# A change to a kernel

A Trainium2 kernel in Tile for eight cores. Each change is traced through the code before it is run; then its result is given, and at the end why.

## The inputs

From the reference program:

~~~python
D_MODEL = 1024
BATCH = 1
SEQ = 256
DEPTH = 1
DEC_BATCH = 1
DEC_SEQ = 2048
PAST_LEN = 256
GRID_W = 64
CONV_DIM = 512
CONV_WIDTH = 31
N_HEADS = 8
QK_NOPE = 64
QK_ROPE = 32
V_DIM = 64
Q_LORA = 256
KV_LORA = 128
N_EXPERTS = 16
EXPERT_FF = 512
EC_FACTOR = 2
ROPE_BASE = 10000.0
Q_BLOCK = 128
EPS = 1e-6
IN_SIZES = (2 * CONV_DIM, Q_LORA, KV_LORA, QK_ROPE, 2 * D_MODEL)
IN_COLS = sum(IN_SIZES)
IN_SPLITS = tuple(int(s) for s in np.cumsum(IN_SIZES)[:-1])
kernel_name = 'hybrid_conformer_mla_ec_moe_diffusion_step'
~~~

The reference program's inputs, by name, type and shape, before any split over the cores:

~~~text
x_prompt: bfloat16 [1, 256, 1024]
x_sample: bfloat16 [1, 2048, 1024]
cache_ckv: bfloat16 [1, 1, 256, 128]
cache_kpe: bfloat16 [1, 1, 256, 32]
c: bfloat16 [1, 1024]
c_ctx: bfloat16 [1024]
w_ada: bfloat16 [1, 1024, 6144]
b_ada: bfloat16 [1, 6144]
norm1: bfloat16 [1, 1024]
w_in: bfloat16 [1, 1024, 3488]
conv_dw: bfloat16 [1, 31, 512]
conv_dw_b: bfloat16 [1, 512]
conv_ln_g: bfloat16 [1, 512]
conv_ln_b: bfloat16 [1, 512]
w_conv_out: bfloat16 [1, 512, 1024]
q_norm: bfloat16 [1, 256]
w_qb: bfloat16 [1, 256, 768]
kv_norm: bfloat16 [1, 128]
w_kvb: bfloat16 [1, 128, 1024]
w_o_mla: bfloat16 [1, 512, 1024]
w_out: bfloat16 [1, 1024, 1024]
norm2: bfloat16 [1, 1024]
w_router: bfloat16 [1, 1024, 16]
w_e_gate: bfloat16 [1, 16, 1024, 512]
w_e_up: bfloat16 [1, 16, 1024, 512]
w_e_down: bfloat16 [1, 16, 512, 1024]
final_norm: bfloat16 [1024]
~~~

## The kernel

This version passes the check below. Parts that the changes do not touch are left out, as marked.

~~~python
import numpy as np
import ml_dtypes
import concourse.bass as bass
from concourse.libnrt import PhysicalAddress
from concourse.replica_groups import get_dma_mask_from_physical, logical_to_physical_core_id
from concourse import mybir
F32 = mybir.dt.float32
F32R = mybir.dt.float32r
F16 = mybir.dt.float16
BF16 = mybir.dt.bfloat16
I32 = mybir.dt.int32
U32 = mybir.dt.uint32
AF = mybir.ActivationFunctionType
OP = mybir.AluOpType
AX = mybir.AxisListType
ALL = ("core_a", "core_b", "hbm")
GROUPS = [list(range(8))]
EPS = 1e-6
def input_shard_spec():
    return {
        "w_ada": (None, None, ALL),
        "b_ada": (None, ALL),
        "w_qb": (None, None, ALL),
        "w_kvb": (None, None, ALL),
        "w_e_gate": (None, ALL, None, None),
        "w_e_up": (None, ALL, None, None),
        "w_e_down": (None, ALL, None, None),
    }
def _tables():
    n, half = 2048, 16
    rows = n // 64
    r = np.repeat(np.arange(rows), 64).astype(np.float32)
    c = np.tile(np.arange(64), rows).astype(np.float32)
    fr = (10000.0 ** (-np.arange(0, half, 2, dtype=np.float32) / half)).astype(np.float32)
    ar, ac = r[:, None] * fr, c[:, None] * fr
    cos = np.concatenate([np.cos(ar), np.cos(ar), np.cos(ac), np.cos(ac)], 1).astype(np.float32)
    sin = np.concatenate([-np.sin(ar), np.sin(ar), -np.sin(ac), np.sin(ac)], 1).astype(np.float32)
    tok = np.concatenate([cos, sin], 1)
    return tok, np.ascontiguousarray(tok.T)
def kernel(tc, ins, outs, dbg=None):
    nc = tc.nc
    P = 128
# ... lines 43 to 66 left out
    NR = 4
# ... lines 68 to 71 left out
    caps = np.tile(np.array([256.0, 32.0], np.float32), (128, 1))
# ... lines 73 to 80 left out
    x_s, x_p = ins["x_sample"], ins["x_prompt"]
    pid = nc.partition_id()
    left = (pid + 7) % 8
    right = (pid + 1) % 8
    import contextlib
    es = contextlib.ExitStack()
    with es:
        const = es.enter_context(tc.tile_pool(name="const", bufs=1))
        dram = es.enter_context(tc.tile_pool(name="dram", bufs=1, space=bass.MemoryType.DRAM))
        ps = es.enter_context(tc.tile_pool(name="ps", bufs=4, space=bass.MemoryType.PSUM))
        wk = es.enter_context(tc.tile_pool(name="wk", bufs=2))
        arena = es.enter_context(tc.tile_pool(name="arena", bufs=1))
        def A(shape, dt, off, name):
            return arena.tile(shape, dt, name=name, offset=off)
        R2, R3, R4, R5, R6, R7, R8, R9, R10 = 55808, 88064, 103936, 112128, 122304, 135456, 144672, 149792, 157984
        def mmt(shape=None, dt=F32):
            return ps.tile(shape or [P, 512], dt, tag="mm", bufs=4, name="mmt")
        def dump(name, ap, eng=None):
            if dbg is not None and name in dbg:
                (eng or nc.sync).dma_start(dbg[name], ap)
        V, S, G, T = nc.vector, nc.scalar, nc.gpsimd, nc.tensor
        id32 = const.tile([P, P], F32, name="id32")
        id16 = const.tile([P, P], F16, name="id16")
        idbf = const.tile([P, P], BF16, name="idbf")
        vrows = const.tile([64, P], BF16, name="vrows")
        V.memset(vrows[:], 0.0)
        xt = A([P, 3, 1024], BF16, R2, "xt")
        wada = A([P, 8, 768], BF16, R2 + 29568, "wada")
        winA = A([P, 8, 1440], BF16, 0, "winA")
        winG = A([P, 8, 2048], BF16, 23040, "winG")
# ... lines 111 to 121 left out
        dwr = const.tile([31, 512], BF16, name="dwr")
        nc.gpsimd.dma_start(dwr[:], ins["conv_dw"][0])
        for k in range(0, 8, 2):
            (nc.sync if k % 4 == 0 else nc.scalar).dma_start(wada[:, k:k + 2, :], wsrc[:, k:k + 2, :])
        nc.sync.dma_start(xt[0:128, 1, :], x_s[0, bass.ds(pid * 256 + 66, 128), :])
        nc.sync.dma_start(xt[62:128, 0, :], x_s[0, bass.ds(pid * 256, 66), :])
        nc.sync.dma_start(xt[0:62, 2, :], x_s[0, bass.ds(pid * 256 + 194, 62), :])
        nc.sync.dma_start(xt[30:62, 0, :], x_p[0, bass.ds(pid * 32, 32), :])
        nc.sync.dma_start(xt[0:15, 0, :], x_p[0, bass.ds(left * 32 + 17, 15), :])
        nc.sync.dma_start(xt[15:30, 0, :], x_p[0, bass.ds(right * 32, 15), :])
# ... lines 132 to 136 left out
        qkg = const.tile([P, 384], BF16, name="qkg")
        nc.sync.dma_start(qkg[:, 0:256], ins["q_norm"][0:1, :].broadcast_to([P, 256]))
        nc.sync.dma_start(qkg[:, 256:384], ins["kv_norm"][0:1, :].broadcast_to([P, 128]))
        rtok = const.tile([P, 3, 64], F32, name="rtok")
        nc.sync.dma_start(rtok[:, 1:3, :], c_tok[bass.ds(pid * 256, 256), :].rearrange("(a p) f -> p a f", p=P))
        V.memset(rtok[:, 0, 0:32], 1.0)
        V.memset(rtok[:, 0, 32:64], 0.0)
        mask = const.tile([P, 2], F32, name="mask")
        nc.sync.dma_start(mask[:], c_msk[bass.ds(pid, 1), :, :].rearrange("o p t -> (o p) t"))
        wkv = const.tile([P, 128], BF16, name="wkv")
        nc.sync.dma_start(wkv[:], ins["w_kvb"][0])
        wqr = const.tile([P, 2, 96], BF16, name="wqr")
        nc.sync.dma_start(wqr[:], ins["w_qb"][0].rearrange("(k p) c -> p k c", p=P))
        cck = const.tile([P, 2, 128], BF16, name="cck")
        nc.sync.dma_start(cck[:], ins["cache_ckv"][0, 0].rearrange("(a p) f -> p a f", p=P))
        ckp = const.tile([P, 2, 32], BF16, name="ckp")
# ... lines 153 to 156 left out
        nc.sync.dma_start(rfeat[64:128, :], c_feat[:, :])
        wco = A([P, 4, 1024], BF16, R4, "wco")
        for q4 in range(4):
            c0 = 1440 + q4 * 512
# ... lines 161 to 163 left out
        partS = dram.tile([2048, 1024], BF16, name="partS")
        partP = dram.tile([256, 1024], BF16, name="partP")
        zt = const.tile([P, 512], BF16, name="zt")
# ... lines 167 to 169 left out
        onesh = const.tile([P, P], F16, name="onesh")
        V.memset(onesh[:], 1.0 / 512)
        onesb = const.tile([P, P], BF16, name="onesb")
        V.memset(onesb[:], 1.0 / 512)
        epst = const.tile([P, 1], F32, name="epst")
        V.memset(epst[:], EPS)
        negh = const.tile([P, 4], F32, name="negh")
# ... lines 177 to 179 left out
        vc = const.tile([P, 64], F32, name="vc")
        V.tensor_copy(vc[:], pv[:, 0:64])
        sg = wk.tile([P, 16], F32, name="sg")
        S.activation(sg[:], vc[:, 0:16], AF.Tanh, scale=0.5)
        sl = wk.tile([P, 16], F32, name="sl")
        V.scalar_tensor_tensor(sl[:], sg[:], 1.0, vc[:, 0:16], OP.add, OP.mult)
        V.tensor_scalar(sl[:], sl[:], 0.5, None, OP.mult)
        st = const.tile([P, 8, 4], F16, name="st")
# ... lines 188 to 194 left out
        mtmp = wk.tile([P, 6, 4], F32, name="mtmp")
        V.tensor_copy(mtmp[:].rearrange("p a b -> p (a b)"), pm[:, 0:24])
        mloc = const.tile([P, 6, 2], F32, name="mloc")
        V.tensor_tensor(mloc[:], mtmp[:, :, 0:2], mtmp[:, :, 2:4], OP.add)
        V.tensor_tensor(mloc[:], mloc[:], vc[:, 24:30].unsqueeze(2).to_broadcast([P, 6, 2]), OP.add)
        mall = const.tile([P, 8, 12], F32, name="mall")
        with tc.collective(replica_groups=GROUPS, shared_outs=[mall[:]], sems=1) as cc:
            (recv,) = cc.sems
            inc = cc.remote_dma_broadcast_einops(mall[:], mloc[:].rearrange("p a b -> p (a b)"), remote_sem=recv, repeat="R p f -> S p R f")
            cc.wait_inc(recv, inc, acquire=[mall[:]])
        ss = const.tile([P, 4], F32, name="ss")
        V.memset(ss[:], 1.0)
        rs = const.tile([P, 4], F32, name="rs")
        xT = A([P, 8, 348], F32, R2 + 18432, "xT")
        xs = [None] * 3
        for t in (1, 0, 2):
            n = 128 if t < 2 else 92
            junk = wk.tile([P, 1024], BF16, name="junk", bufs=1)
# ... lines 213 to 215 left out
        for t in (1, 0, 2):
            n = 128 if t < 2 else 92
            xs[t] = A([P, 1024], F32, R2 + 6144 + t * 4096, f"xs{t}")
            V.tensor_scalar(xs[t][0:n, :], xt[0:n, t, :], rs[0:n, t:t + 1], None, OP.mult)
        for k in range(8):
# ... lines 221 to 226 left out
        a1 = const.tile([P, 8, 2], F32, name="a1")
# ... lines 228 to 231 left out
        for k in range(8):
            htmp = wk.tile([P, 288], F32, name="htmp")
# ... lines 234 to 242 left out
        TT = ((0, 32), (32, 128), (160, 128))
        kvout = const.tile([32, 160], BF16, name="kvout")
        qs = const.tile([P, 6], F32, name="qs")
        V.memset(qs[:], 1.0)
        qr = const.tile([P, 6], F32, name="qr")
        pqs = [ps.tile([P, 512], F32, tag=tg, bufs=2, name="pq") for tg in ("o", "o", "st")]
# ... lines 249 to 252 left out
        for t, (o, n) in enumerate(TT):
            pq = pqs[t]
            for k in range(8):
                T.matmul(pq[0:n, 0:416], hl[:, k, o:o + n], winA[:, k, 1024:1440], start=False, stop=(k == 7))
            qkv = A([P, 416], F32, R2 + 6144 + t * 1664, f"qkv{t}")
            V.tensor_copy(qkv[0:n, :], pq[0:n, 0:416])
            junk = wk.tile([P, 1024], BF16, name="junk", bufs=1)
# ... lines 260 to 262 left out
        for t, (o, n) in enumerate(TT):
# ... lines 264 to 266 left out
            qkv = qkvs[t]
            qn = A([P, 512], F32, R2 + 11136 + (t % 2) * 2048, f"qn{t}")
            V.tensor_scalar(qn[0:n, 0:256], qkv[0:n, 0:256], qr[0:n, 2 * t:2 * t + 1], float(96 ** -0.5), OP.mult, OP.mult)
            V.tensor_tensor(qn[0:n, 0:256], qn[0:n, 0:256], qkg[0:n, 0:256], OP.mult)
            V.scalar_tensor_tensor(qn[0:n, 256:384], qkv[0:n, 256:384], qr[0:n, 2 * t + 1:2 * t + 2], qkg[0:n, 256:384], OP.mult, OP.mult)
            kr = qkv[0:n, 384:416]
            ksw = wk.tile([P, 32], F32, name="ksw")
# ... lines 274 to 291 left out
            V.tensor_tensor(snd[96:128, 6, o:o + n], pt[0:32, 384:384 + n], snd[64:96, 6, o:o + n], OP.subtract)
        gat = A([P, 8, 7, 288], F16, R2, "gat")
        kvd = dram.tile([32, 8, 160], BF16, name="kvd")
        with tc.collective(replica_groups=GROUPS, shared_outs=[gat[:], kvd[:]], sems=2) as cc:
            s0, s1 = cc.sems
            inc = cc.remote_dma_broadcast_einops(gat[:].rearrange("p r a b -> p r (a b)"), snd[:].rearrange("p a b -> p (a b)"), remote_sem=s0, repeat="R p f -> S p R f")
            inc2 = cc.remote_dma_broadcast_einops(kvd[:], kvout[:], remote_sem=s1, repeat="R p f -> S p R f")
            cc.wait_inc(s0, inc, acquire=[gat[:]])
            cc.wait_inc(s1, inc2, acquire=[kvd[:]])
        pdw = mmt([P, 512], BF16)
        for ch in range(4):
            T.transpose(pdw[:, ch * 32:ch * 32 + 31], dwr[:, ch * 128:(ch + 1) * 128], idbf[0:31, 0:31])
        dwT = const.tile([P, 4, 32], BF16, name="dwT")
        V.tensor_scalar(dwT[:, :, 0:31], pdw[:, 0:128].rearrange("p (a b) -> p a b", a=4)[:, :, 0:31], 0.5, None, OP.mult)
        hgb = const.tile([P, 8], F32, name="hgb")
        V.tensor_scalar(hgb[:], vc[:, 34:42], 0.5, None, OP.mult)
        diags = []
        for ch in range(4):
            dg = A([P, 31, 128], BF16, (R3, R3 + 7936, R7, R3)[ch], f"diag{ch}")
            diags.append(dg)
            G.tensor_tensor(dg[:], idbf[:].unsqueeze(1).to_broadcast([P, 31, 128]), dwT[:, ch, 0:31].unsqueeze(2).to_broadcast([P, 31, 128]), OP.mult)
# ... lines 313 to 315 left out
        for ch in range(4):
# ... lines 317 to 319 left out
            sgb = wk.tile([P, 348], F32, name="sgb", bufs=1)
            S.activation(sgb[:], pb[:, 0:348], AF.Tanh, scale=0.5)
            pa = mmt()
            for k in range(8):
                T.matmul(pa[:, 0:348], winA[:, k, ch * 128:128 + ch * 128], hh[:, k, :], start=(k == 0), stop=(k == 7))
            for (src, n, dst) in ((30, 32, 15), (62, 256, 77), (0, 15, 0), (15, 15, 47), (318, 15, 62), (333, 15, 333)):
                V.scalar_tensor_tensor(vt[:, ch, dst:dst + n], sgb[:, src:src + n], 1.0, pa[:, src:src + n], OP.add, OP.mult)
        def conv_taps():
            for ch in range(4):
                pc = ps.tile([P, 512], F32, tag="o", bufs=2, name="pc")
                for tap in range(31):
                    T.matmul(pc[:, 0:318], diags[ch][:, tap, :], vt[:, ch, tap:tap + 318], start=(tap == 0), stop=(tap == 30))
                    if tap % 4 == 3:
                        yield
                S.activation(cv[:, ch, 0:32], pc[:, 0:32], AF.Identity, bias=vc[:, 30 + ch:31 + ch])
                S.activation(cv[:, ch, 32:288], pc[:, 62:318], AF.Identity, bias=vc[:, 30 + ch:31 + ch])
                V.tensor_copy(cvh[:, ch, :], cv[:, ch, :])
                yield
# ... lines 338 to 361 left out
        mrow = const.tile([P, 2, 48], F32, name="mrow")
        V.tensor_copy(mrow[:], mv.rearrange("p g w -> p w g"))
        t2 = wk.tile([P, 2, 8], F32, name="t2")
# ... lines 365 to 370 left out
        mr = const.tile([96, P], F32, name="mr")
        V.tensor_copy(mr[:], pr[0:96, 0:128])
        mr16 = const.tile([96, P], F16, name="mr16")
        V.tensor_copy(mr16[:], pr[0:96, 0:128])
        mdram = dram.tile([2, 48, P], F32, name="mdram")
        nc.sync.dma_start(mdram[:].rearrange("w g p -> (w g) p"), mr[:])
        mdram16 = dram.tile([2, 48, P], F16, name="mdram16")
        nc.sync.dma_start(mdram16[:].rearrange("w g p -> (w g) p"), mr16[:])
        wq = const.tile([P, 2, 128], BF16, name="wq")
# ... lines 380 to 382 left out
        KA = A([97, 2560], F32R, 0, "KA")
        QA = A([97, 2304], F32R, 10240, "QA")
        ckT = A([P, 256], BF16, 19456, "ckT")
        ckP = A([P, 2, 8, 32], F16, 19968, "ckP")
        VA = A([P, 20, 128], F16, R8, "VA")
# ... lines 388 to 390 left out
        id32r = const.tile([P, P], F32R, name="id32r")
        V.tensor_copy(id32r[:], id32[:])
        one1 = const.tile([P, 1], F32, name="one1")
# ... lines 394 to 405 left out
        def cpr(h, a=0, n=256):
            return ckP[:, h, :, :].rearrange("p a b -> p (a b)")[:, a:a + n]
        QS = QA[:, 0:2048].rearrange("p (b r t) -> p r b t", b=4, r=8)
# ... lines 409 to 424 left out
        def build_q(m):
# ... lines 426 to 433 left out
            if m < 4:
                for r in range(2):
                    (S.copy if r else V.tensor_copy)(QS[0:64, 2 * m + r, :, :], pq[0:64, r * 256:r * 256 + 256].rearrange("p (b t) -> p b t", b=4))
                qm = wk.tile([P, 512], F32, name="qm", bufs=1)
# ... lines 438 to 459 left out
        def gate(j):
            pg = mmt()
            for k in range(8):
                T.matmul(pg[:, 0:288], winG[:, k, j * 128:128 + j * 128], hh[:, k, 30:318], start=(k == 0), stop=(k == 7))
            S.activation((cg if j < 8 else ga)[:, j % 8, :], pg[:, 0:288], AF.Tanh, scale=0.5)
        def wco_unit(j):
            pg = mmt()
            for k in range(4):
                T.matmul(pg[:, 0:288], wco[:, k, j * 128:(j + 1) * 128], cs[:, k, :], start=(k == 0), stop=(k == 3))
            V.scalar_tensor_tensor(cg[:, j, :], cg[:, j, :], 1.0, pg[:, 0:288], OP.add, OP.mult)
# ... lines 470 to 482 left out
        def gates():
            for j in range(16):
                gate(j)
                yield
        def wcos():
            for j in range(8):
                wco_unit(j)
                yield
        def chain(*gens):
            for g in gens:
                yield from g
        def merge(*streams):
            live = [[g, n, 0] for g, n in streams]
            while live:
                st_ = min(live, key=lambda z: z[2] / z[1])
                try:
                    next(st_[0])
                    st_[2] += 1
                except StopIteration:
                    live.remove(st_)
        def view(t_, a, t):
            o, n = TT[t]
            return t_[:, a * o:a * o + a * n].rearrange("p (a f) -> p a f", a=a)
        def pass1(b):
            tiles = range(16, 18) if b == 4 else range(4 * b, 4 * b + 4)
            keysets = [(2304, 256)] if b == 4 else [(i * 512, 512 if i < 4 else 256) for i in range(5)]
            for z in tiles:
                mx = wk.tile([P, 5], F32, name="mx", bufs=3)
# ... lines 511 to 522 left out
        def pass2(b, odst):
            chunks = range(18, 20) if b == 4 else range(18)
            n = 256 if b == 4 else 512
            po = ps.tile([P, 512], F32, tag="o", bufs=2, name="po")
            pend = []
            def pv(last):
                ch, pe, first = pend.pop(0)
                T.matmul(po[:, 0:n], VA[:, ch, :], pe[:, 0:n], start=first, stop=last)
            for i, ch in enumerate(chunks):
                pS = ps.tile([P, 512], F32, tag="st", bufs=2, name="pS")
                T.matmul(pS[:, 0:n], KA[:, ch * 128:(ch + 1) * 128], QA[:, b * 512:b * 512 + n], start=True, stop=True)
                pe = wk.tile([P, 512], F16, name="pe", bufs=4)
# ... lines 535 to 542 left out
        def epilogue(b, n, po, odst):
            nq = n // 128
            srow = wk.tile([65, 512], F32, name="srow", bufs=1)
# ... lines 546 to 550 left out
            rc4 = wk.tile([P, 4], F32, name="rc4")
            V.reciprocal(rc4[:, 0:nq], pr_[:, 0:nq])
            rrep = wk.tile([P, 4, 64], F32R, name="rrep", bufs=1)
# ... lines 554 to 558 left out
            rc = wk.tile([64, 512], F32, name="rc", bufs=1)
# ... lines 560 to 562 left out
        def exchange_o(t):
            src, dst = view(osb, 8, t), view(oal, 8, t)
            with tc.collective(replica_groups=GROUPS, shared_outs=[dst], sems=1) as cc:
                (s0,) = cc.sems
                inc = cc.remote_dma_broadcast_einops(dst, src, remote_sem=s0, rearrange="R p S f -> S p R f")
                cc.wait_inc(s0, inc, acquire=[dst])
        def tail(t):
            o, n = TT[t]
# ... lines 571 to 575 left out
            for g in range(2):
                pa = mmt()
                for j in range(4):
                    for k in range(4):
                        T.matmul(pa[:, j * 128:j * 128 + n], wo[:, k, (4 * g + j) * 128:(4 * g + j + 1) * 128], o4[:, k, :], start=(k == 0), stop=(k == 3))
                aog = wk.tile([P, 4, 128], F32, name="aog", bufs=1)
                p3 = pa[:].rearrange("p (b c) -> p b c", b=4)[:, :, 0:n]
                V.scalar_tensor_tensor(aog[:, :, 0:n], ga[:, 4 * g:4 * g + 4, o:o + n], 1.0, p3, OP.add, OP.mult)
                V.tensor_tensor(mix[:, 4 * g:4 * g + 4, o:o + n], aog[:, :, 0:n], cg[:, 4 * g:4 * g + 4, o:o + n], OP.add)
                yield
            yield
            junk = wk.tile([P, 1024], BF16, name="junk", bufs=1)
# ... lines 588 to 608 left out
            h2b = wk.tile([P, 1024], BF16, name="h2b", tag="b2k")
# ... lines 610 to 618 left out
            lg = wk.tile([P, 16], F32, name="lg")
# ... lines 620 to 622 left out
            nm = wk.tile([P, 2], F32, name="nm")
            V.tensor_reduce(nm[0:n, 0:1], lg[0:n, :], AX.X, OP.max, negate=True)
            ex = wk.tile([P, 16], F32, name="ex")
# ... lines 626 to 628 left out
            ex3 = wk.tile([P, 16, 3], BF16, name="ex3")
# ... lines 630 to 639 left out
        def gather_h2(t):
            n = TT[t][1]
            dst = h2dP[:]
            with tc.collective(replica_groups=GROUPS, shared_outs=[dst], sems=1) as cc:
                (s0,) = cc.sems
                inc = cc.remote_dma_broadcast_einops(dst, h2d_in[t][:, :], remote_sem=s0, repeat="R t d -> S (R t) d")
                cc.wait_inc(s0, inc, acquire=[dst])
        def ov(t, b):
            return view(osb, 8, t) if t == 0 else view(osb, 8, t)[:, :, (b % 2) * 64:(b % 2) * 64 + 64]
        def run(g):
            for _ in g:
                pass
        def rest(t):
            yield from tail(t)
            if t == 0:
                gather_h2(t)
            yield
# ... lines 657 to 660 left out
        lp = es.enter_context(tc.tile_pool(name="lp", bufs=1))
        wo = A([P, 4, 1024], BF16, R2, "wo")
        nc.sync.dma_start(wo[:], ins["w_o_mla"][0].rearrange("(k p) c -> p k c", p=P))
        wout = A([P, 8, 1024], BF16, R2 + 8192, "wout")
        nc.sync.dma_start(wout[:], ins["w_out"][0].rearrange("(k p) c -> p k c", p=P))
        xm = A([P, 3, 1024], BF16, R2 + 24576, "xm")
        nc.sync.dma_start(xm[0:32, 0, :], x_p[0, bass.ds(pid * 32, 32), :])
        nc.sync.dma_start(xm[:, 1:3, :], x_s[0, bass.ds(pid * 256, 256), :].rearrange("(a p) f -> p a f", p=P))
        wr = lp.tile([P, 8, 16], BF16, name="wr")
        nc.sync.dma_start(wr[:], ins["w_router"][0].rearrange("(k p) c -> p k c", p=P))
        wr32 = lp.tile([P, 8, 16], F32, name="wr32")
        G.tensor_copy(wr32[:], wr[:])
        wrA = lp.tile([P, 2, 8, 16], F32, name="wrA")
        pcs = mmt()
        for w in range(2):
            G.tensor_tensor(wrA[:, w, :, :], wr32[:], mrow[:, w, 32:40].unsqueeze(2).to_broadcast([P, 8, 16]), OP.mult)
            for k in range(8):
                T.matmul(pcs[0:1, w * 16:w * 16 + 16], mrow[:, w, 24 + k:25 + k], wr32[:, k, :], start=(k == 0), stop=(k == 7))
        crow = lp.tile([1, 160], F32, name="crow")
        V.memset(crow[:, 32:160], 1.0)
        V.tensor_copy(crow[:, 0:32], pcs[0:1, 0:32])
        pcs2 = mmt()
        T.matmul(pcs2[:, 0:32], crow[:, 32:160], crow[:, 0:32], start=True, stop=True)
        cstT = lp.tile([P, 32], F32, name="cstT")
        V.tensor_copy(cstT[:], pcs2[:, 0:32])
        rowv = {}
        for (nm, g0, dt, off) in (("g1", 16, F16, R3 + 8192), ("A2", 32, F32, R9), ("B2", 24, F32, R3), ("g2", 40, F16, R9 + 8192)):
            for w in range(2):
                sz = 4096 if dt == F32 else 2048
                rt_ = A([P, 1024], dt, off + w * sz, f"{nm}{w}")
                rowv[nm, w] = rt_
                src = (mdram if dt == F32 else mdram16)[w:w + 1, g0:g0 + 8, :].rearrange("w g p -> w (g p)")
                nc.sync.dma_start(rt_[:], src.broadcast_to([P, 1024]))
        triT = lp.tile([P, 384], BF16, name="triT")
        nc.sync.dma_start(triT[:], c_tri[:, :])
        selT = lp.tile([P, 256], F32, name="selT")
        nc.sync.dma_start(selT[:], c_sel[:, :])
        bselT = lp.tile([6, 130], BF16, name="bselT")
        nc.sync.dma_start(bselT[:], c_bsel[:, :])
        pstT = lp.tile([P, NR], I32, name="pstT")
        nc.sync.dma_start(pstT[:], c_pst[:, :])
        capT = lp.tile([P, 2], F32, name="capT")
        nc.sync.dma_start(capT[:], c_caps[:, :])
        payT = lp.tile([P, 18, 2, 4], F16, name="payT")
        payS = lp.tile([P, 18, 2], F16, name="payS")
        nc.sync.dma_start(payS[:].rearrange("p a b -> p (a b)"), c_pay[:, :])
        for e in range(2):
            G.tensor_copy(payT[:, :, e, 0:2], payS[:])
        iot = lp.tile([P, 256], F16, name="iot")
        G.iota(iot[:], [[1, 256]], base=0, channel_multiplier=0, allow_small_or_imprecise_dtypes=True)
        Z = A([P, 18, 97], F16, R3 + 12288, "Z")
        G.memset(Z[:], 0.0)
        p1s = chain(pass1(4), pass1(0), pass1(1), pass1(2), pass1(3))
        def take(g, n):
            for _ in range(n):
                try:
                    next(g)
                except StopIteration:
                    return
                yield
        merge((chain(conv_norm(), gates(), wcos()), 29), (take(p1s, 36), 36))
        we = []
        def load_w(e, which):
            off = ((23040, 31232, 39424), (47616, 0, 8192))[e][which]
            nm = ("w_e_gate", "w_e_up", "w_e_down")[which]
            t_ = A([P, 8, 512] if which < 2 else [P, 4, 1024], BF16, off, f"we{e}{which}")
            if e == 1:
                G.tensor_copy(t_[0:6, 0, 0:1], af[:, 0, 0:1])
            nc.sync.dma_start(t_[:], ins[nm][0, e].rearrange("(k p) c -> p k c", p=P))
            return t_
        we.append([load_w(0, i) for i in range(3)])
        fnb = A([P, 1024], BF16, R4 + 28672, "fnb")
        nc.sync.dma_start(fnb[:], ins["final_norm"][:].unsqueeze(0).broadcast_to([P, 1024]))
        osb = A([64, 8 * 288], F16, R4 + 12288, "osb")
        oal = A([64, 8 * 288], F16, R4 + 16896, "oal")
        oap = A([P, 4 * 288], F16, R4 + 21504, "oap")
        mix = A([P, 8, 288], F16, R4 + 23808, "mix")
        x2 = A([P, 3, 1024], F32, R4, "x2")
        s2 = lp.tile([P, 6], F32, name="s2")
        V.memset(s2[:], 1.0)
        r2 = lp.tile([P, 4], F32, name="r2")
        h2d_in = [dram.tile([n, 1024], BF16, name=f"h2d_in{t}") for t, (o, n) in enumerate(TT)]
        h2dS = dram.tile([2048, 1024], BF16, name="h2dS")
        h2dP = dram.tile([256, 1024], BF16, name="h2dP")
        affT = lp.tile([48, 288], BF16, name="affT")
        epi = []
        def flush():
            yield
            while epi:
                yield from epi.pop(0)
        def ex_o(t):
            yield from flush()
            exchange_o(t)
            yield
        merge((pass2(4, ov(0, 4)), 3))
        merge((pass2(0, ov(1, 0)), 19), (take(p1s, 21), 21), (ex_o(0), 10))
        merge((pass2(1, ov(1, 1)), 19), (take(p1s, 21), 21), (flush(), 5))
        merge((pass2(2, ov(2, 2)), 19), (take(p1s, 99), 10), (chain(ex_o(1), rest(0)), 25))
        merge((pass2(3, ov(2, 3)), 19), (chain(flush(), rest(1)), 22))
        run(ex_o(2))
        run(tail(2))
        nc.sync.dma_start(outs[2][0, 0].rearrange("(r t) f -> t r f", r=8), kvd[:, :, 0:128])
        nc.sync.dma_start(outs[3][0, 0].rearrange("(r t) f -> t r f", r=8), kvd[:, :, 128:160])
        dump("x2", x2[:])
        af = A([6, 8, 288], BF16, R7 + 4608, "af")
        with tc.collective(replica_groups=GROUPS, shared_outs=[af[:], h2dS[0:1024, :], h2dS[1024:2048, :]], sems=3) as cc:
            i0 = cc.remote_dma_broadcast_einops(af[:], affT[:], remote_sem=cc.sems[0], rearrange="R (S a) f -> S a R f")
            cc.wait_inc(cc.sems[0], i0, acquire=[af[:]])
            for t in (1, 2):
                dst = h2dS[(t - 1) * 1024:t * 1024, :]
                i1 = cc.remote_dma_broadcast_einops(dst, h2d_in[t][:, :], remote_sem=cc.sems[t], repeat="R t d -> S (R t) d")
                cc.wait_inc(cc.sems[t], i1, acquire=[dst])
        we.append([load_w(1, i) for i in range(3)])
        afb = A([P, 8, 288], F32, R2, "afb")
        afh = A([P, 8, 288], BF16, R7, "afh")
        for r in range(8):
            pb = mmt()
            T.matmul(pb[:, 0:288], bselT[:, 0:128], af[:, r, :], start=True, stop=True)
            V.tensor_copy(afh[:, r, :], pb[:, 0:288].bitcast(BF16).rearrange("p (f two) -> p f two", two=2)[:, :, 1])
            S.copy(afb[:, r, :], pb[:, 0:288])
        pk = mmt()
        afp = lp.tile([6, 256], BF16, name="afp")
        G.tensor_copy(afp[:].rearrange("p (r t) -> p r t", r=8), af[:, :, 0:32])
        for ch in range(18):
            if ch < 16:
                src = af[:, ch // 2, 32 + (ch % 2) * 128:160 + (ch % 2) * 128]
            else:
                src = afp[:, (ch - 16) * 128:(ch - 15) * 128]
            T.matmul(pk[:, ch * 2:ch * 2 + 2], src, bselT[:, 128:130], start=True, stop=True)
        afk = lp.tile([P, 18, 2], F32, name="afk")
        V.tensor_copy(afk[:].rearrange("p a b -> p (a b)"), pk[:, 0:36])
        lo = lp.tile([P, 2], I32, name="lo")
        V.memset(lo[:], 0)
        cj = A([P, 8, 256], BF16, R2 + 25600, "cj")
        cjp = wk.tile([P, 8, 32], BF16, name="cjp", bufs=1)
        for i in range(NR):
            th = wk.tile([P, 2], I32, name="th")
            V.tensor_tensor(th[:], lo[:], pstT[:, i:i + 1].to_broadcast([P, 2]), OP.add)
            thf = th[:].bitcast(F32)
            cnt = wk.tile([P, 2], F32, name="cnt")
            src = afh if i < 2 else afb
            G.tensor_scalar(cjp[:], src[:, :, 0:32], thf[:, 1:2], None, OP.is_ge)
            V.tensor_scalar(cj[:], src[:, :, 32:288], thf[:, 0:1], None, OP.is_ge, OP.add, accum_out=cnt[:, 0:1])
            V.tensor_reduce(cnt[:, 1:2], cjp[:].rearrange("p a b -> p (a b)"), AX.X, OP.add)
            se = wk.tile([P, 2], BF16, name="se")
            V.tensor_tensor(se[:], cnt[:], capT[:], OP.is_ge)
            pn = mmt()
            T.matmul(pn[:, 0:2], triT[:, 256:384], se[:], start=True, stop=True)
            dl = wk.tile([P, 2], I32, name="dl")
            V.tensor_scalar(dl[:], pn[:, 0:2], float(1 << (24 - 6 * i)), None, OP.mult)
            V.tensor_tensor(lo[:], lo[:], dl[:], OP.add)
        pth = mmt()
        for e in range(2):
            T.matmul(pth[:, e * 2:e * 2 + 2], selT[:, e * 128:(e + 1) * 128], lo[:].bitcast(F32), start=True, stop=True)
        thr = lp.tile([P, 2, 2], F32, name="thr")
        V.tensor_copy(thr[:].rearrange("p a b -> p (a b)"), pth[:, 0:4])
        mk = lp.tile([P, 18, 2], BF16, name="mk")
        V.tensor_tensor(mk[:, 0:16, :], afk[:, 0:16, :], thr[:, :, 0].unsqueeze(1).to_broadcast([P, 16, 2]), OP.is_ge)
        V.tensor_tensor(mk[:, 16:18, :], afk[:, 16:18, :], thr[:, :, 1].unsqueeze(1).to_broadcast([P, 2, 2]), OP.is_ge)
        exc = lp.tile([P, 18, 2], BF16, name="exc")
        V.memset(exc[:], 0.0)
        ca = wk.tile([P, 16, 2], F32, name="ca")
        V.tensor_copy(ca[:], mk[:, 0:16, :])
        for sft in (1, 2, 4, 8):
            cb = wk.tile([P, 16, 2], F32, name="cb")
            V.tensor_copy(cb[:, 0:sft, :], ca[:, 0:sft, :])
            V.tensor_tensor(cb[:, sft:16, :], ca[:, sft:16, :], ca[:, 0:16 - sft, :], OP.add)
            ca = cb
        V.tensor_copy(exc[:, 1:16, :], ca[:, 0:15, :])
        V.tensor_copy(exc[:, 17, :], mk[:, 16, :])
        pp = mmt()
        T.matmul(pp[:, 0:36], triT[:, 0:128], mk[:].rearrange("p a b -> p (a b)"), start=True, stop=False)
        T.matmul(pp[:, 0:36], triT[:, 128:256], exc[:].rearrange("p a b -> p (a b)"), start=False, stop=True)
        pos = lp.tile([P, 18, 2], F32, name="pos")
        pf = pos[:].rearrange("p a b -> p (a b)")
        V.tensor_scalar(pf, pp[:, 0:36], 1.0, None, OP.add)
        V.tensor_tensor(pos[:], pos[:], mk[:], OP.mult)
        V.tensor_scalar(pf, pf, -1.0, None, OP.add)
        V.tensor_copy(payT[:, :, :, 2], afk[:])
        V.tensor_tensor(payT[:, :, :, 3], afk[:], payT[:, :, :, 2], OP.subtract)
        ix = lp.tile([P, 6, 4], F32, name="ix")
        V.memset(ix[:], 0.0)
        idx = lp.tile([P, 6], I32, name="idx")
        val = lp.tile([P, 6], F32, name="val")
        for e in range(2):
            pidx = mmt()
            oh = A([P, 16, 256], F16, R2 + 9216 + e * 8192, f"oh{e}")
            ohp = lp.tile([P, 2, 32], F16, name="ohp", tag=f"ohp{e}")
            for ch in range(16):
                V.tensor_scalar(oh[:, ch, :], iot[:], pos[:, ch, e:e + 1], None, OP.is_equal)
            for ch in range(2):
                V.tensor_scalar(ohp[:, ch, :], iot[:, 0:32], pos[:, 16 + ch, e:e + 1], None, OP.is_equal)
            for hf in range(2):
                for ch in range(16):
                    T.matmul(pidx[:, hf * 4:hf * 4 + 4], oh[:, ch, hf * 128:(hf + 1) * 128], payT[:, ch, e, :], start=(ch == 0), stop=(ch == 15))
            for ch in range(2):
                T.matmul(pidx[0:32, 8:12], ohp[:, ch, :], payT[:, 16 + ch, e, :], start=(ch == 0), stop=(ch == 1))
            V.tensor_copy(ix[:, 3 * e:3 * e + 2, :].rearrange("p a b -> p (a b)"), pidx[:, 0:8])
            V.tensor_copy(ix[0:32, 3 * e + 2, :], pidx[0:32, 8:12])
            c = slice(3 * e, 3 * e + 3)
            V.scalar_tensor_tensor(idx[:, c], ix[:, c, 0], 64.0, ix[:, c, 1], OP.mult, OP.add)
            V.tensor_tensor(val[:, c], ix[:, c, 2], ix[:, c, 3], OP.add)
        for e in range(2):
            wg_, wu_, wd_ = we[e]
            xgT = A([P, 8, 288], BF16, R7 + e * 4608, f"xgT{e}")
            groups = [(3 * e + 2, 32, 256), (3 * e, 128, 0), (3 * e + 1, 128, 128)]
            for (g, n, c0) in groups:
                xg = A([P, 1024], BF16, R4 + 12288 + g * 2048, f"xg{g}")
                nc.gpsimd.indirect_dma_start(out=xg[0:n, :], out_offset=None, in_=(h2dP if n == 32 else h2dS)[:], in_offset=bass.IndirectOffsetOnAxis(ap=idx[0:n, g:g + 1].bitcast(U32), axis=0))
                for hb in range(2):
                    px = mmt([P, 1024], BF16)
                    for b in range(4):
                        T.transpose(px[:, b * 128:b * 128 + n], xg[0:n, (hb * 4 + b) * 128:(hb * 4 + b + 1) * 128], idbf[0:n, 0:n])
                    p3 = px[:, 0:512].rearrange("p (b c) -> p b c", b=4)[:, :, 0:n]
                    (V.tensor_copy if hb else S.copy)(xgT[:, hb * 4:hb * 4 + 4, c0:c0 + n], p3)
            ac = A([P, 4, 288], BF16, R8 + e * 2304, f"ac{e}")
            for j in range(4):
                pg = mmt()
                pu = mmt()
                for k in range(8):
                    T.matmul(pg[:, 0:288], wg_[:, k, j * 128:(j + 1) * 128], xgT[:, k, :], start=(k == 0), stop=(k == 7))
                for k in range(8):
                    T.matmul(pu[:, 0:288], wu_[:, k, j * 128:(j + 1) * 128], xgT[:, k, :], start=(k == 0), stop=(k == 7))
                sl_ = wk.tile([P, 288], F32, name="sl_")
                S.activation(sl_[:], pg[:, 0:288], AF.Silu)
                V.tensor_tensor(ac[:, j, :], sl_[:], pu[:, 0:288], OP.mult)
            for (g, n, c0) in groups:
                ysb = A([P, 1024], BF16, R3 + g * 2048, f"ysb{g}")
                for hf in range(2):
                    py = mmt()
                    for k in range(4):
                        T.matmul(py[0:n, :], ac[:, k, c0:c0 + n], wd_[:, k, hf * 512:(hf + 1) * 512], start=(k == 0), stop=(k == 3))
                    if hf:
                        V.tensor_scalar(ysb[0:n, 512:1024], py[0:n, :], val[0:n, g:g + 1], None, OP.mult)
                    else:
                        S.activation(ysb[0:n, 0:512], py[0:n, :], AF.Copy, scale=val[0:n, g:g + 1])
                nc.gpsimd.indirect_dma_start(out=(partP if n == 32 else partS)[:], out_offset=bass.IndirectOffsetOnAxis(ap=idx[0:n, g:g + 1].bitcast(U32), axis=0), in_=ysb[0:n, :], in_offset=None, compute_op=(OP.add if e == 1 else OP.bypass))
        s3 = lp.tile([P, 6], F32, name="s3")
        ORD = (1, 2, 0)
        recv = [A([P, 8, 1024], BF16, (65536, 16384, 32768)[t], f"recv{t}") for t in range(3)]
        ye = [A([P, 8, 1024], BF16, (R4 + 12288, 49152, 0)[t], f"ye{t}") for t in range(3)]
        nn = [TT[t][1] for t in range(3)]
        shared = [recv[t][0:nn[t]] for t in ORD] + [ye[t][0:nn[t]] for t in ORD]
        for t in ORD:
            V.memset(ye[t][0:nn[t]], 0.0)
        with tc.collective(replica_groups=GROUPS, shared_outs=shared, sems=6) as cc:
            inc = [None] * 6
            for t in ORD:
                src = partP[:] if t == 0 else partS[(t - 1) * 1024:t * 1024, :]
                inc[t] = cc.remote_dma_broadcast_einops(recv[t][0:nn[t]], src, remote_sem=cc.sems[t], rearrange="R (S t) d -> S t R d")
            for t in ORD:
                o, n = TT[t]
                w = 1 if t == 0 else 0
                cc.wait_inc(cc.sems[t], inc[t], acquire=[recv[t][0:n]])
                tm = A([P, 1024], F32, (R3, R9, R9 + 4096)[t], f"tm{t}")
                yo = ye[t][:, 0, :]
                junk = wk.tile([P, 1024], BF16, name="junk", bufs=1)
                for hf in range(2):
                    c = slice(hf * 512, (hf + 1) * 512)
                    pc = mmt()
                    for r in range(8):
                        T.matmul(pc[0:n, :], idbf[0:n, 0:n], recv[t][0:n, r, c], start=(r == 0), stop=(r == 7))
                    V.tensor_tensor(tm[0:n, c], pc[0:n, :], rowv["g2", w][0:n, c], OP.mult)
                    V.tensor_tensor(tm[0:n, c], tm[0:n, c], x2[0:n, t, c], OP.add)
                    S.activation(junk[0:n, c], tm[0:n, c], AF.Square, accum_out=s3[0:n, 2 * t + hf:2 * t + hf + 1])
                rr = wk.tile([P, 1], F32, name="rr")
                V.tensor_tensor(rr[0:n, :], s3[0:n, 2 * t:2 * t + 1], s3[0:n, 2 * t + 1:2 * t + 2], OP.add)
                S.activation(rr[0:n, :], rr[0:n, :], AF.Sqrt, scale=1.0 / 1024, bias=epst[0:n, 0:1])
                V.reciprocal(rr[0:n, :], rr[0:n, :])
                V.tensor_tensor(tm[0:n, 0:512], tm[0:n, 0:512], fnb[0:n, 0:512], OP.mult)
                S.activation(yo[0:n, 0:512], tm[0:n, 0:512], AF.Copy, scale=rr[0:n, 0:1])
                V.scalar_tensor_tensor(yo[0:n, 512:1024], tm[0:n, 512:1024], rr[0:n, 0:1], fnb[0:n, 512:1024], OP.mult, OP.mult)
                for arm in tc.SwitchCoreId([mybir.EngineType.Pool], n=128):
                    me = arm.logical % 8
                    root = arm.logical - me
                    root_phys = logical_to_physical_core_id(root, arm.node_id_4)
                    if me:
                        pa = PhysicalAddress.from_phys(root_phys, node_id=arm.node_id_4)
                        cc.remote_dma(ye[t][0:n, me, :], yo[0:n, :], remote_sem=cc.sems[3 + t], pid=pa.pnc, routing_id=pa.rid, dma_engine_mask=get_dma_mask_from_physical(int(arm) % 128, root_phys))
                    else:
                        total = sum(bin(get_dma_mask_from_physical(logical_to_physical_core_id(root + r, arm.node_id_4), root_phys)).count("1") for r in range(1, 8))
                        cc.wait_inc(cc.sems[3 + t], total, acquire=[ye[t][0:n]])
            for t in ORD:
                if t == 0:
                    nc.sync.dma_start(outs[0][0].rearrange("(r t) d -> t r d", r=8), ye[0][0:32])
                else:
                    dst = outs[1][0].rearrange("(r t) d -> t r d", r=8)[(t - 1) * 128:t * 128]
                    nc.sync.dma_start(dst[:, 0:4], ye[t][:, 0:4])
                    nc.scalar.dma_start(dst[:, 4:8], ye[t][:, 4:8])
~~~

## The check

Each version is built for the chip and then run in the instruction-level simulator with its race detector on. The run must end, and the outputs must be finite and agree with the reference within bounds. A version can fail by a data race, a semaphore race, a deadlock, NaN or inf, wrong values, a read of memory that it has not written, or a refusal by the build. The simulator fills memory that was never written with NaN and refuses most reads of bytes that still belong to an earlier tile. Tile gives a tile its slot at its first write; tiles of one tag take their slots in the order in which the code first writes them, while other ready work may be reordered; a deadlock over slots is found when the kernel is built. The race detector takes semaphore waits and drains, with what follows from them, as order. Queue order serves between TensorE's matmuls and transposes, except in the row-tile case below; on another engine it does not order a compute instruction's write after an earlier compute instruction's read, whatever the distance. It also counts as data races, when nothing orders them, two engines on one PSUM bank and 32-partition quadrant, reads included; two matmuls from different row tiles of one tiling mode into one bank and quadrant; and two Pool instructions in which different Q7 cores both read or both write the same 16 partitions, the cores being counted from each operand's start partition. A wait on an engine's compute instruction covers its earlier compute instructions. Most reads of SBUF or PSUM bytes last written under another tensor's name are refused, padding included.

## Change 1, to the kernel above

~~~diff
--- before.py
+++ after.py
@@ -902,7 +902,7 @@
         nn = [TT[t][1] for t in range(3)]
         shared = [recv[t][0:nn[t]] for t in ORD] + [ye[t][0:nn[t]] for t in ORD]
         for t in ORD:
-            V.memset(ye[t][0:nn[t]], 0.0)
+            pass
         with tc.collective(replica_groups=GROUPS, shared_outs=shared, sems=6) as cc:
             inc = [None] * 6
             for t in ORD:
@@ -946,4 +946,4 @@
                 else:
                     dst = outs[1][0].rearrange("(r t) d -> t r d", r=8)[(t - 1) * 128:t * 128]
                     nc.sync.dma_start(dst[:, 0:4], ye[t][:, 0:4])
-                    nc.scalar.dma_start(dst[:, 4:8], ye[t][:, 4:8])
+                    nc.sync.dma_start(dst[:, 4:8], ye[t][:, 4:8])
~~~

### Trace

1. Hunks in order.
- Hunk 1 replaces `V.memset(ye[t][0:nn[t]], 0.0)` with `pass`, for t in `ORD = (1, 2, 0)`. It touches `ye1` (128 partitions), `ye2` (128) and `ye0` (32), each 8×1024 BF16, which is 16384 bytes per partition. Arena offsets are 49152, 0 and R4+12288 = 116224.
- Hunk 2 moves the store `dst[:, 4:8] <- ye[t][:, 4:8]` for t = 1, 2 from `nc.scalar` to `nc.sync`. Shapes and indices are unchanged.

2. Hunk 2: is a plain store legal on the SP queue, and does the move drop an order? The line above it already issues `dst[:, 0:4]` from `nc.sync`. The Trainium skill's DMA page says that SP and ACT both issue hardware-generated DMAs onto the same 16 engines. The two stores write disjoint r ranges, 0:4 and 4:8, and read disjoint slots of `ye[t]`, so they need no mutual order. Tile generates the semaphore wait against the writers of `ye`. The move closes as harmless.

3. Hunk 1: which writers of `ye[t]` remain? There are two.
- Local: `yo = ye[t][:, 0, :]`, written by `S.activation(yo[0:n, 0:512], ...)` and `V.scalar_tensor_tensor(yo[0:n, 512:1024], ...)`. This covers slot 0, all 1024 columns, n partitions.
- Remote: `cc.remote_dma(ye[t][0:n, me, :], yo[0:n, :], ..., pid=pa.pnc, ...)`, issued only under `if me:`, where `root_phys` is the physical id of `root = arm.logical - me`, so the destination is always the group's root.

4. Trips of the arms by core, for t = 1.
- Core 0: `me = 0`. It sends nothing and executes `cc.wait_inc(cc.sems[4], total, acquire=[ye[1][0:128]])`. Slots 1 to 7 arrive from cores 1 to 7, and slot 0 is its own. All eight slots are written.
- Core 1: `me = 1`. It writes its own slot 0 and sends it to slot 1 on core 0. Nothing is addressed to core 1.
- Core 4: the same, to slot 4 on core 0.
- Core 7: the same, to slot 7 on core 0.
Thus on cores 1 to 7, slots 1 to 7 of each `ye[t]` have no writer under that name. Formerly the memset was that writer.

5. Do those cores read these slots? The closing loop `for t in ORD:` stands outside the `SwitchCoreId` arms, so all eight cores run it. For t = 1, `dst[:, 0:4]` reads slots 0 to 3 and `dst[:, 4:8]` reads slots 4 to 7. For t = 2 the same. For t = 0 `outs[0]` reads `ye[0][0:32]`, all eight slots. On core 1 only slot 0 is backed by a write.

6. Does listing `ye` in `shared_outs` write the bytes? `shared = [...] + [ye[t][0:nn[t]] for t in ORD]` declares destinations. `recv` stands there too without a memset, but its bytes come from `remote_dma_broadcast_einops(recv[t][0:nn[t]], ...)`, which lands on every core. For `ye` on cores 1 to 7 no printed transfer lands, so the declaration alone supplies no data.

7. What do the bytes hold? `ye1` occupies 49152..65536 per partition.
- `we10` was loaded at 47616..55808.
- `afb` was written at R2 = 55808..65024.
- `oh0` starts at R2+9216 = 65024.
Slot 0 of `ye1` is 49152..51200, and slots 1 to 7 are 51200..65536, all last written as `we10`, `afb` and `oh0`. `ye2` at 0..16384 lies over `we11` (0..8192) and `we12` (8192..16384). `ye0` at 116224..132608 lies over `xg0` to `xg5` (116224..128512), with `mix` (127744..132352) beyond them. The stale bytes belong to earlier tiles, and the check refuses such a read instead of returning NaN.

8. Does removing the memset also open a race on slot reuse? The collective's declared destinations and the first local write of `yo` now begin the `ye` tiles. Tile must release the earlier `we1*`, `afb`, `oh*` and `xg*` users first, as it must for `recv1` at 16384, which has no local write before its collective either. No unordered pair appears in the printed lines. The internals of the collective's entry are not printed, so a race remains only a remote possibility.

9. Values on core 0 are unaffected: every slot it stores is written and acquired through `total`. Waits on `cc.sems[3 + t]` and their increments are unchanged, so no deadlock or semaphore race follows from the diff.

10. Ranking: the certain fault is the output store on cores 1 to 7, reading seven of eight slots of `ye[t]` which nothing on those cores writes any longer. It holds on every schedule. The bytes carry earlier tiles' data, so the forecast is a refused read in the closing stores. The remaining doubt is whether `shared_outs` by itself counts as a write.

Verdict before the run: it reads memory that it has not written, or goes out of bounds (chance of passing: 10 in 100).

### Result

The version read memory that it had not written, or went out of bounds.

~~~text
concourse.bass_interp.WorkerFailure: Worker process crashed during simulation: 2 (exit code 1), 3 (exit code 1), 4 (exit code 1), 5 (exit code 1), 6 (exit code 1), 7 (exit code 1), 8 (exit code 1)
Worker 2 raised RuntimeError: Attempt to read data for sbuf tensor ye1_3070 (id: 358) accessed memory that's potentially conflicting with
- we10_2422 (line 94, id: 287)
- afb_2431 (line 94, id: 290)
~~~

## Why change 1 failed

Another version passed the same check. Against the failing version (the hunks that bear on the fault; one other is left out):

~~~diff
--- before.py
+++ after.py
@@ -860,6 +860,9 @@
             c = slice(3 * e, 3 * e + 3)
             V.scalar_tensor_tensor(idx[:, c], ix[:, c, 0], 64.0, ix[:, c, 1], OP.mult, OP.add)
             V.tensor_tensor(val[:, c], ix[:, c, 2], ix[:, c, 3], OP.add)
+        ye = [None] * 3
+        ye[0] = A([P, 2, 1024], BF16, 16384, "ye0")
+        G.memset(ye[0][:], 0.0)
         for e in range(2):
             wg_, wu_, wd_ = we[e]
             xgT = A([P, 8, 288], BF16, R7 + e * 4608, f"xgT{e}")
@@ -884,8 +887,10 @@
                 sl_ = wk.tile([P, 288], F32, name="sl_")
                 S.activation(sl_[:], pg[:, 0:288], AF.Silu)
                 V.tensor_tensor(ac[:, j, :], sl_[:], pu[:, 0:288], OP.mult)
+            ye[1 + e] = A([P, 8, 1024], BF16, (R2, 23040)[e], f"ye{1 + e}")
+            G.memset(ye[1 + e][:], 0.0)
             for (g, n, c0) in groups:
-                ysb = A([P, 1024], BF16, R3 + g * 2048, f"ysb{g}")
+                ysb = A([P, 1024], BF16, R3 + 512 + g * 2048, f"ysb{g}")
                 for hf in range(2):
                     py = mmt()
                     for k in range(4):
@@ -897,12 +902,9 @@
                 nc.gpsimd.indirect_dma_start(out=(partP if n == 32 else partS)[:], out_offset=bass.IndirectOffsetOnAxis(ap=idx[0:n, g:g + 1].bitcast(U32), axis=0), in_=ysb[0:n, :], in_offset=None, compute_op=(OP.add if e == 1 else OP.bypass))
         s3 = lp.tile([P, 6], F32, name="s3")
         ORD = (1, 2, 0)
-        recv = [A([P, 8, 1024], BF16, (65536, 16384, 32768)[t], f"recv{t}") for t in range(3)]
-        ye = [A([P, 8, 1024], BF16, (R4 + 12288, 49152, 0)[t], f"ye{t}") for t in range(3)]
+        recv = [A([P, 8, 1024], BF16, (39424, R2 + 16384, 0)[t], f"recv{t}") for t in range(3)]
         nn = [TT[t][1] for t in range(3)]
-        shared = [recv[t][0:nn[t]] for t in ORD] + [ye[t][0:nn[t]] for t in ORD]
-        for t in ORD:
-            pass
+        shared = [recv[t][0:nn[t]] for t in ORD] + [ye[t][:] for t in ORD]
         with tc.collective(replica_groups=GROUPS, shared_outs=shared, sems=6) as cc:
             inc = [None] * 6
             for t in ORD:
~~~

The message has workers 2 to 8 fail and worker 1 not, and names a read of `ye1` in bytes of `we10` and `afb`. The deciding rule is the check's own: most reads of bytes still holding an earlier tile are refused.

Change 1 put `pass` where `V.memset(ye[t][0:nn[t]], 0.0)` stood. After that, a non-root core writes only `yo = ye[t][:, 0, :]`. Each `cc.remote_dma(ye[t][0:n, me, :], ...)` goes to the root, so only the root gets slots 1 to 7. Yet every core runs the closing stores.

For `ye1` (49152 to 65536), `dst[:, 0:4]` reads 49152 to 57344. Slot 0 ends at 51200. Beyond it lie `we10` (to 55808) and `afb` (from 55808), exactly the two named. That this store is the one is likely. `oh0` starts at 65024, inside the other store's range.

The repair's `G.memset(ye[0][:], 0.0)` and `G.memset(ye[1 + e][:], 0.0)` write the whole tiles before the collective; in the passing kernel `V.memset` wrote all eight slots of the partitions that are stored (of `ye0` only 32). This defines the bytes, though they carry no result.

On a chip (not run) cores 1 to 7 would store leftovers where the passing kernel stores zeros beside a misplaced own slot. Since that passes, those outputs likely do not count, so only the checker objects.

The trace in hindsight. The forecast was right, for the real cause. Steps 4 and 5 decided it: nothing on cores 1 to 7 writes slots 1 to 7, and all cores store them. Step 7's overlaps recount correctly, and the message names its first two, `we10` and `afb`.

Step 4 has one false wording: core 0 "executes `cc.wait_inc(cc.sems[4], total, ...)`". The call by default executes nothing; it declares the gain, and the later reads of `ye[1]` wait for it.

The result settles step 10's doubt, "whether `shared_outs` by itself counts as a write": it does not, for this read. Step 8's remark on slot reuse rests on the collective's unprinted entry, and the message neither confirms nor refutes it.

To carry over. When a change drops a memset of a gather buffer, list per core which slots a local write or an arriving transfer fills, and compare them with what every core's final store reads; a `shared_outs` entry did not count as a write here.
